# A change to a kernel

A Trainium2 kernel in Tile. Each change is traced through the code before it is run; then its result is given, and at the end why.

## The inputs

From the reference program:

~~~python
D_MODEL = 1024
BATCH = 1
SEQ = 1024
DEPTH = 1
CHUNK = 64
LEFT_CHUNKS = 8
BAND = (LEFT_CHUNKS + 1) * CHUNK
Q_BLOCK = 128
EPS = 1e-6
NEG = -1e30
A_HEADS = 8
A_HEAD_DIM = 64
A_WIDTH = A_HEADS * A_HEAD_DIM
REL_CLIP = 128
B_HEADS = 4
B_HEAD_DIM = 64
B_V_DIM = 2 * B_HEAD_DIM
B_QK_WIDTH = B_HEADS * 2 * B_HEAD_DIM
B_WIDTH = B_HEADS * B_V_DIM
T5_BUCKETS = 32
T5_MAX_DIST = 128
N_BRANCH = 2
D_FF = 2816
MIX_IN = 3 * A_WIDTH + 2 * B_QK_WIDTH + B_WIDTH + N_BRANCH * D_MODEL
SPLITS = list(np.cumsum([A_WIDTH, A_WIDTH, A_WIDTH, B_QK_WIDTH, B_QK_WIDTH, B_WIDTH]).tolist())
kernel_name = "hybrid_chunk_band_diff_attn_gated_macaron"
_drawn_inputs = setup_inputs
def setup_inputs(seed: int = 0) -> dict:
    key = jax.random.key(seed)
    ks = jax.random.split(key, 24)
    def dense(k, shape, fan_in):
        return jax.random.normal(k, shape, jnp.float32) * (fan_in ** -0.5)
    def gain(k, shape):
        return 1.0 + 0.05 * jax.random.normal(k, shape, jnp.float32)
    L = DEPTH
    return {
        "x": jax.random.normal(ks[0], (BATCH, SEQ, D_MODEL), jnp.float32),
        "ffn1_norm": gain(ks[1], (L, D_MODEL)),
        "ffn1_w_in": dense(ks[2], (L, D_MODEL, 2 * D_FF), D_MODEL),
        "ffn1_w_out": dense(ks[3], (L, D_FF, D_MODEL), D_FF),
        "mix_norm": gain(ks[4], (L, D_MODEL)),
        "w_mix_in": dense(ks[5], (L, D_MODEL, MIX_IN), D_MODEL),
        "b_gate": 0.02 * jax.random.normal(ks[6], (L, N_BRANCH * D_MODEL), jnp.float32),
        "rel_bias_a": 0.1 * jax.random.normal(ks[7], (L, A_HEADS, 2 * REL_CLIP + 1), jnp.float32),
        "lambda_q1": 0.1 * jax.random.normal(ks[8], (L, B_HEAD_DIM), jnp.float32),
        "lambda_k1": 0.1 * jax.random.normal(ks[9], (L, B_HEAD_DIM), jnp.float32),
        "lambda_q2": 0.1 * jax.random.normal(ks[10], (L, B_HEAD_DIM), jnp.float32),
        "lambda_k2": 0.1 * jax.random.normal(ks[11], (L, B_HEAD_DIM), jnp.float32),
        "subln_g": gain(ks[12], (L, B_V_DIM)),
        "t5_bias": 0.1 * jax.random.normal(ks[13], (B_HEADS, T5_BUCKETS), jnp.float32),
        "w_branch_a": dense(ks[14], (L, A_WIDTH, D_MODEL), A_WIDTH),
        "w_branch_b": dense(ks[15], (L, B_WIDTH, D_MODEL), B_WIDTH),
        "w_o": dense(ks[16], (L, D_MODEL, D_MODEL), D_MODEL),
        "ffn2_norm": gain(ks[17], (L, D_MODEL)),
        "ffn2_w_in": dense(ks[18], (L, D_MODEL, 2 * D_FF), D_MODEL),
        "ffn2_w_out": dense(ks[19], (L, D_FF, D_MODEL), D_FF),
        "final_norm": gain(ks[20], (D_MODEL,)),
    }
def setup_inputs(seed=0):
    import zlib
    import numpy as np
    out = dict(_drawn_inputs(seed))
    spreads = {}
    factors = {'b_gate': 8.0,
     'rel_bias_a': 8.0,
     'lambda_k1': 8.0,
     'lambda_q2': 8.0,
     'subln_g': 3.158,
     't5_bias': 2.675,
     'ffn2_norm': 3.146}
    for name, (base, spread) in spreads.items():
        noise = np.random.default_rng([zlib.crc32(name.encode()), seed]).standard_normal(out[name].shape)
        drawn = base * np.exp(spread * noise) if base else spread * noise
        out[name] = __import__('jax').numpy.asarray(drawn.astype(out[name].dtype))
    for name, factor in factors.items():
        out[name] = (out[name] * factor).astype(out[name].dtype)
    return out
~~~

## The kernel

This version passes the check below.

~~~python
import math
from contextlib import ExitStack
import concourse.bass as bass
import concourse.tile as tile
from concourse import mybir
from concourse.masks import make_identity
from concourse._compat import with_exitstack
F32 = mybir.dt.float32
F32R = mybir.dt.float32r
AF = mybir.ActivationFunctionType
ALU = mybir.AluOpType
PSUM = bass.MemoryType.PSUM
DRAM = bass.MemoryType.DRAM
P = 128
S = 1024
D = 1024
NT = S // P
KT = D // P
HALF = 512
FF = 2816
NF = FF // P
A_HEADS, A_DIM = 8, 64
B_HEADS, B_DIM = 4, 64
REL_CLIP = 128
EPS = 1e-6
BIG = 1e30
LAMBDA_INIT = 0.8 - 0.6 * math.exp(0.0)
QA, KA, VA, QB, KB, VB, GATE = 0, 512, 1024, 1536, 2048, 2560, 3072
T5_RUNS = [
    (-1023, -91, 15), (-90, -64, 14), (-63, -46, 13), (-45, -32, 12),
    (-31, -23, 11), (-22, -16, 10), (-15, -12, 9), (-11, -8, 8),
    (-7, -7, 7), (-6, -6, 6), (-5, -5, 5), (-4, -4, 4), (-3, -3, 3),
    (-2, -2, 2), (-1, -1, 1), (0, 0, 0), (1, 1, 17), (2, 2, 18), (3, 3, 19),
    (4, 4, 20), (5, 5, 21), (6, 6, 22), (7, 7, 23), (8, 11, 24),
    (12, 15, 25), (16, 22, 26), (23, 31, 27), (32, 45, 28), (46, 128, 29),
]
RAW, WU, TF, TT = 5, 20, 10, 4
WA = 640
EA = 768
WB = 1024
EB = 1152
@with_exitstack
def hybrid_layer_kernel(ctx, tc, x, ffn1_norm, ffn1_w_in, ffn1_w_out, mix_norm, w_mix_in,
                        b_gate, rel_bias_a, lambda_q1, lambda_k1, lambda_q2, lambda_k2,
                        subln_g, t5_bias, w_branch_a, w_branch_b, w_o, ffn2_norm,
                        ffn2_w_in, ffn2_w_out, final_norm, out):
    nc = tc.nc
    x, out = x[0], out[0]
    w_mix = w_mix_in[0]
    const = ctx.enter_context(tc.tile_pool(name="const", bufs=1))
    small = ctx.enter_context(tc.tile_pool(name="small", bufs=4))
    sb = ctx.enter_context(tc.tile_pool(name="sb", bufs=1))
    dram = ctx.enter_context(tc.tile_pool(name="dram", bufs=1, space=DRAM))
    def big(shape, name, dtype=F32R):
        return sb.tile(shape, dtype, tag="big", bufs=14, name=name)
    def raw_tile(shape, name="raw", dtype=F32):
        return sb.tile(shape, dtype, tag="raw", bufs=RAW, name=name)
    def unit(shape, name="unit"):
        return sb.tile(shape, F32R, tag="w", bufs=WU, name=name)
    def temp(shape, name="temp"):
        return sb.tile(shape, F32, tag="f", bufs=TF, name=name)
    def wtemp(shape, name, dtype=F32):
        return sb.tile(shape, dtype, tag="t", bufs=TT, name=name)
    def branch_unit(shape, name):
        return wtemp(shape, name, F32R)
    ident = const.tile([P, P], F32, name="ident")
    make_identity(nc, ident)
    neg_half = const.tile([P, 1], F32, name="neg_half")
    nc.vector.memset(neg_half, -0.5)
    def split(src, hi, lo, scale=None, on_pool=False):
        if scale is None:
            nc.scalar.copy(out=hi, in_=src)
        else:
            nc.scalar.activation(out=hi, in_=src, func=AF.Copy, scale=scale)
        h = hi.bitcast(F32)
        if scale is None:
            (nc.gpsimd if on_pool else nc.vector).tensor_tensor(out=lo, in0=src, in1=h, op=ALU.subtract)
        else:
            nc.vector.scalar_tensor_tensor(out=lo, in0=src, scalar=scale, in1=h,
                                           op0=ALU.mult, op1=ALU.subtract)
    def split_units(src, make=unit):
        hi, lo = (make(list(src.shape), n) for n in ("whi", "wlo"))
        split(src, hi, lo)
        return hi, lo
    def add(out_, a, b, op=ALU.add):
        nc.vector.tensor_tensor(out=out_, in0=a, in1=b, op=op)
    def w_cols(w, c0, n, k0=0, nk=KT):
        return w.rearrange("(k p) f -> p k f", p=P)[:, k0:k0 + nk, c0:c0 + n]
    def load(src, tile_):
        nc.sync.dma_start(out=tile_, in_=src)
        return tile_
    def move(eng, dst, src):
        eng.dma_start(out=dst.bitcast(F32), in_=src.bitcast(F32))
    def mm3(ps, a, b, first, last):
        nc.tensor.matmul(ps, a[0], b[0], start=first, stop=False)
        nc.tensor.matmul(ps, a[0], b[1], start=False, stop=False)
        nc.tensor.matmul(ps, a[1], b[0], start=False, stop=last)
    def load_gain(g):
        t = sb.tile([P, D], F32, tag="gain", bufs=1, name="gain")
        nc.scalar.dma_start(out=t, in_=g.partition_broadcast(P))
        return t
    def rstd_of(ssq, n):
        v = small.tile([P, 1], F32, tag="v", name="v")
        nc.vector.tensor_scalar(out=v, in0=ssq, scalar1=1.0 / n, scalar2=EPS,
                                op0=ALU.mult, op1=ALU.add)
        r = small.tile([P, 1], F32, tag="r", name="r")
        nc.gpsimd.tensor_tensor(out=r, in0=v, in1=neg_half, op=ALU.pow)
        return r
    def rms_row(xt, gain, dst, on_pool):
        ssq = small.tile([P, 2], F32, tag="ssq", name="ssq")
        halves = [slice(d * HALF, (d + 1) * HALF) for d in range(2)]
        for d, c in enumerate(halves):
            nc.scalar.activation(out=dst[d], in_=xt[:, c], func=AF.Square, accum_out=ssq[:, d:d + 1])
        nc.vector.tensor_tensor(out=ssq[:, 0:1], in0=ssq[:, 0:1], in1=ssq[:, 1:2], op=ALU.add)
        r = rstd_of(ssq[:, 0:1], D)
        for d, c in enumerate(halves):
            if on_pool:
                nc.scalar.activation(out=dst[d], in_=xt[:, c], func=AF.Copy, scale=r)
                nc.gpsimd.tensor_tensor(out=dst[d], in0=dst[d], in1=gain[:, c], op=ALU.mult)
            else:
                nc.vector.scalar_tensor_tensor(out=dst[d], in0=xt[:, c], scalar=r, in1=gain[:, c],
                                               op0=ALU.mult, op1=ALU.mult)
    PRODUCTS = (("A11", "B11"), ("A12", "B21"), ("S1", "T1"), ("S2", "T2"),
                ("S3", "T3"), ("S4", "B22"), ("A22", "N4"))
    U_OPS = tuple(a for a, _ in PRODUCTS)
    def new_u():
        return {n: tuple(big([P, 4, HALF], f"{n}{c}") for c in "hl") for n in U_OPS}
    def norm_pair(pr, xt, gain, u, ps, on_pool=True):
        xn = []
        for h in range(2):
            n = [temp([P, HALF], "xn") for _ in range(2)]
            rms_row(xt[h], gain, n, on_pool and pr < 3)
            xn.append(n)
        c = slice(pr * P, (pr + 1) * P)
        def block(h, d):
            tr = ps.tile([P, 4, P], F32, tag="tr", bufs=2, name="tr")
            for k in range(4):
                nc.tensor.transpose(tr[:, k, :], xn[h][d][:, k * P:(k + 1) * P], ident)
            return tr
        def put(name, src, on_pool=False):
            hi, lo = u[name]
            split(src, hi[:, :, c], lo[:, :, c], on_pool=on_pool)
        a21 = temp([P, 4, P], "a21")
        nc.scalar.copy(out=a21, in_=block(1, 0))
        a22 = block(1, 1)
        s1 = temp([P, 4, P], "s1")
        add(s1, a22, a21)
        put("A22", a22)
        a11 = block(0, 0)
        put("A11", a11)
        s2, s3, s4 = (temp([P, 4, P], f"s{n}") for n in (2, 3, 4))
        add(s2, s1, a11, ALU.subtract)
        add(s3, a11, a21, ALU.subtract)
        a12 = block(0, 1)
        put("A12", a12)
        add(s4, a12, s2, ALU.subtract)
        for n, s in (("S1", s1), ("S2", s2), ("S4", s4), ("S3", s3)):
            put(n, s, n in ("S4", "S3"))
    def weight_ops(blocks, shape):
        t = {}
        def diff(name, a, b):
            t[name] = wtemp(shape, name)
            add(t[name], a, b, ALU.subtract)
            return t[name]
        def get(name):
            if name == "T1":
                diff("T1", blocks["B12"], blocks["B11"])
            elif name == "T2":
                diff("T2", blocks["B22"], t["T1"])
            elif name == "T3":
                diff("T3", blocks["B22"], blocks["B12"])
            elif name == "N4":
                diff("N4", blocks["B21"], t["T2"])
            return split_units(t[name] if name in t else blocks[name])
        return get
    class Combine:
        def __init__(self, ps, shape, sink):
            self.ps, self.shape, self.sink, self.held = ps, shape, sink, {}
        def acc(self):
            n = math.prod(self.shape[1:])
            full = self.ps.tile([P, HALF], F32, tag="mm", bufs=6, name="prod")[:, :n]
            return full if len(self.shape) == 2 else full.rearrange("p (a b) -> p a b", a=self.shape[1])
        def after(self, m, p):
            h = self.held
            if m == 0:
                h["u"] = temp(self.shape, "u")
                nc.scalar.copy(out=h["u"], in_=p)
            elif m == 1:
                c11 = temp(self.shape, "c11")
                add(c11, p, h["u"])
                self.sink(0, 0, c11)
            elif m == 2:
                h["p5"] = p
            elif m == 3:
                add(h["u"], p, h["u"])
                h["c12"] = temp(self.shape, "c12")
                add(h["c12"], h["p5"], h["u"])
            elif m == 4:
                add(h["u"], p, h["u"])
                c22 = temp(self.shape, "c22")
                add(c22, h["p5"], h["u"])
                self.sink(1, 1, c22)
            elif m == 5:
                add(h["c12"], p, h["c12"])
                self.sink(0, 1, h["c12"])
            else:
                add(h["u"], p, h["u"])
                self.sink(1, 0, h["u"])
    def strassen_t(w, c1, c2, u, ps, make_sink, pieces=1):
        r1, r2 = (load(w_cols(w, c, P), raw_tile([P, KT, P])) for c in (c1, c2))
        get = weight_ops({"B11": r1[:, :4], "B21": r1[:, 4:], "B12": r2[:, :4], "B22": r2[:, 4:]},
                         [P, 4, P])
        n = HALF // pieces
        ops = {}
        for piece in range(pieces):
            c = slice(piece * n, (piece + 1) * n)
            ch = Combine(ps, [P, n], make_sink(piece * n, n))
            for m, (an, bn) in enumerate(PRODUCTS):
                if piece == 0:
                    ops[bn] = get(bn)
                acc = ch.acc()
                for k in range(4):
                    mm3(acc, [v[:, k, :] for v in ops[bn]], [v[:, k, c] for v in u[an]], k == 0, k == 3)
                ch.after(m, acc)
    def ffn_in(w_in, u, ps, h_d, extra=None):
        for j in range(NF):
            if j == 3 and extra:
                extra(ps)
            def make_sink(c0, n, j=j):
                keep = {}
                def sink(th, blk, ap):
                    if blk == 0:
                        nc.scalar.activation(out=ap, in_=ap, func=AF.Silu)
                    keep[th, blk] = ap
                    if (th, 0) in keep and (th, 1) in keep:
                        h = keep[th, 1]
                        nc.vector.tensor_tensor(out=h, in0=h, in1=keep[th, 0], op=ALU.mult)
                        nc.sync.dma_start(out=h_d[j][:, th * HALF + c0:th * HALF + c0 + n], in_=h)
                return sink
            strassen_t(w_in, j * P, FF + j * P, u, ps, make_sink, 2 if j == 0 else 1)
    def ffn_out(w_out, h_d, x_src, x_part, ps, finish):
        xu = [big([P, 2, D], "x", F32) for _ in range(NT // 2)]
        xs = [xu[t // 2][:, t % 2, :] for t in range(NT)]
        for t in range(NT):
            nc.scalar.dma_start(out=xs[t], in_=x_src[t])
        for g in range(NF // 2):
            last = g == NF // 2 - 1
            hs, ws = [], []
            for j in (2 * g, 2 * g + 1):
                hr = load(h_d[j], raw_tile([P, S]))
                wr = load(w_out[j * P:(j + 1) * P, :], raw_tile([P, D]))
                hs.append([split_units(hr[:, c * HALF:(c + 1) * HALF]) for c in range(2)])
                ws.append([split_units(wr[:, c * HALF:(c + 1) * HALF]) for c in range(2)])
            for t in ([4, 0, 5, 1, 6, 2, 7, 3] if last else range(NT)):
                xt = xs[t]
                if last:
                    xt = load(x_part[t], raw_tile([P, D], "xt"))
                tc_ = slice((t % 4) * P, (t % 4 + 1) * P)
                for dh in range(2):
                    c = slice(dh * HALF, (dh + 1) * HALF)
                    po = ps.tile([P, HALF], F32, tag="mm", bufs=6, name="po")
                    for n in range(2):
                        mm3(po, [v[:, tc_] for v in hs[n][t // 4]], ws[n][dh], n == 0, n == 1)
                    nc.vector.scalar_tensor_tensor(out=xt[:, c], in0=po, scalar=0.5, in1=xt[:, c],
                                                   op0=ALU.mult, op1=ALU.add)
                if last:
                    finish(t, xt)
                elif g == NF // 2 - 2:
                    nc.sync.dma_start(out=x_part[t], in_=xt)
    def drams(n, shape, name, dtype=F32):
        return [dram.tile(shape, dtype, name=f"{name}{i}") for i in range(n)]
    h_d = drams(NF, [P, S], "h")
    x_part = drams(NT, [P, D], "xp")
    x_mid = drams(NT, [P, D], "xm")
    x_mix = drams(NT, [P, D], "xx")
    q_d = drams(8, [2, P, S], "q", F32R)
    k_d = drams(8, [2, P, S], "k", F32R)
    v_d = drams(2, [S, 2 * HALF], "v", F32R)
    g_d = drams(2 * KT, [P, S], "g")
    ta_d = drams(KT, [P, S], "ta")
    diag_a = dram.tile([A_HEADS, P, EA], F32, name="diag_a")
    diag_b = dram.tile([B_HEADS, P, EB], F32, name="diag_b")
    rows = lambda a: [a[t * P:(t + 1) * P, :] for t in range(NT)]
    gsub = const.tile([P, P], F32, name="gsub")
    bg = const.tile([P, 16], F32, name="bg")
    neg_lam = const.tile([P, 1], F32, name="neg_lam")
    lams = []
    def skewed(diag, h, length, p0, p1, c0, c1):
        return bass.AP(diag.tensor, diag.offset + h * P * length + P - 1 + p0 * (length - 1) + c0,
                       [[length - 1, p1 - p0], [1, c1 - c0]])
    def setup(ps):
        def stage(shape, name):
            return sb.tile(shape, F32, tag="gain", bufs=1, name=name)
        ea = stage([A_HEADS, EA], "ea")
        n_clip = EA - (2 * REL_CLIP + 1)
        nc.scalar.dma_start(out=ea[:, n_clip:], in_=rel_bias_a[0])
        nc.vector.tensor_scalar(out=ea[:, n_clip:], in0=ea[:, n_clip:], scalar1=-1.0, scalar2=None, op0=ALU.mult)
        nc.vector.tensor_copy(out=ea[:, :n_clip], in_=ea[:, n_clip:n_clip + 1].to_broadcast([A_HEADS, n_clip]))
        nc.scalar.dma_start(out=diag_a, in_=ea.unsqueeze(1).to_broadcast([A_HEADS, P, EA]))
        tb = small.tile([B_HEADS, 32], F32, tag="tb", bufs=1, name="tb")
        nc.scalar.dma_start(out=tb, in_=t5_bias)
        for e0, e1 in ((0, EB - HALF), (EB - HALF, EB)):
            eb = stage([B_HEADS, EB - HALF], "eb")
            for lo, hi, b in T5_RUNS:
                i0, i1 = max(lo + 1023, e0), min(hi + 1024, e1)
                if i0 < i1:
                    nc.vector.tensor_scalar(out=eb[:, i0 - e0:i1 - e0],
                                            in0=tb[:, b:b + 1].to_broadcast([B_HEADS, i1 - i0]),
                                            scalar1=-1.0, scalar2=None, op0=ALU.mult)
            nc.scalar.dma_start(out=diag_b[:, :, e0:e1],
                                in_=eb[:, :e1 - e0].unsqueeze(1).to_broadcast([B_HEADS, P, e1 - e0]))
        far = small.tile([64, 64], F32, tag="far", bufs=1, name="far")
        nc.vector.memset(far, BIG)
        for diag, heads, length, w in ((diag_a, A_HEADS, EA, WA), (diag_b, B_HEADS, EB, WB)):
            for h in range(heads):
                nc.gpsimd.dma_start(out=skewed(diag, h, length, 0, 64, w - 64, w), in_=far)
                if diag is diag_a:
                    nc.gpsimd.dma_start(out=skewed(diag, h, length, 64, P, 0, 64), in_=far)
        for q, k in ((lambda_q1, lambda_k1), (lambda_q2, lambda_k2)):
            qk = []
            for v in (q, k):
                vt = small.tile([P, B_DIM], F32, tag="lv", bufs=2, name="lv")
                nc.scalar.dma_start(out=vt, in_=v[0].partition_broadcast(P))
                qk.append(vt)
            dot = small.tile([P, 1], F32, tag="dot", name="dot")
            nc.vector.tensor_tensor_reduce(out=qk[0], in0=qk[0], in1=qk[1], scale=1.0, scalar=0.0,
                                           op0=ALU.mult, op1=ALU.add, accum_out=dot)
            lams.append(dot)
        nc.scalar.dma_start(out=gsub, in_=subln_g[0].partition_broadcast(P))
        nc.vector.tensor_scalar(out=gsub, in0=gsub, scalar1=1.0 - LAMBDA_INIT, scalar2=None, op0=ALU.mult)
        bg_rows = stage([16, P], "bg_rows")
        nc.scalar.dma_start(out=bg_rows, in_=b_gate[0].rearrange("(j p) -> j p", p=P))
        trb = ps.tile([P, 4, P], F32, tag="tr", bufs=2, name="trb")
        nc.tensor.transpose(trb[:, 0, :16], bg_rows, ident[:16, :16])
        nc.vector.tensor_copy(out=bg, in_=trb[:, 0, :16])
    gain = load_gain(ffn1_norm[0])
    with tc.tile_pool(name="ps1", bufs=1, space=PSUM) as ps:
        u = new_u()
        for pr in range(4):
            xt = [raw_tile([P, D], "xt") for _ in range(2)]
            for h in (1, 0):
                (nc.sync if h else nc.scalar).dma_start(out=xt[h], in_=rows(x)[pr + 4 * h])
            norm_pair(pr, xt, gain, u, ps, False)
        ffn_in(ffn1_w_in[0], u, ps, h_d, setup)
        gain = load_gain(mix_norm[0])
        u2 = {}
        pair = {}
        def finish1(t, xt):
            if not u2:
                u2.update(new_u())
            nc.sync.dma_start(out=x_mid[t], in_=xt)
            pair[t // 4] = xt
            if t < 4:
                norm_pair(t, [pair[0], pair[1]], gain, u2, ps)
        ffn_out(ffn1_w_out[0], h_d, rows(x), x_part, ps, finish1)
        def project_v(br, c0):
            rw = [load(w_cols(w_mix, c0, HALF, 2 * r, 2), raw_tile([P, 2, HALF])) for r in range(4)]
            gets = [weight_ops({"B11": rw[q][:, :, :256], "B12": rw[q][:, :, 256:],
                                "B21": rw[2 + q][:, :, :256], "B22": rw[2 + q][:, :, 256:]},
                               [P, 2, 256]) for q in range(2)]
            def make_sink(a):
                def sink(th, blk, ap):
                    for s in range(2):
                        o = sb.tile([P, HALF], F32R, tag="f", bufs=TF, name="vo")
                        if br == 0:
                            hi = bass.AP(o.tensor, o.offset, [o.ap[0], [256, 2], [192, 2], [1, 64]])
                            lo = bass.AP(o.tensor, o[:, 64:65].offset, [o.ap[0], [256, 2], [64, 2], [1, 64]])
                            src = ap[:, s, :].rearrange("p (a b d) -> p a b d", a=2, b=2)
                        else:
                            hi, lo = (o.rearrange("p (h c d) -> p h c d", h=2, c=2)[:, :, c, :] for c in range(2))
                            src = ap[:, s, :].rearrange("p (h d) -> p h d", h=2)
                        split(src, hi, lo)
                        t = 4 * th + 2 * a + s
                        move(nc.sync, v_d[br][t * P:(t + 1) * P, blk * HALF:(blk + 1) * HALF], o)
                return sink
            ch = [Combine(ps, [P, 2, 256], make_sink(a)) for a in range(2)]
            for ms in ((0, 1, 2), (3, 4), (5, 6)):
                ops = {}
                for a in range(2):
                    for m in ms:
                        an, bn = PRODUCTS[m]
                        if a == 0:
                            ops[m] = [g(bn) for g in gets]
                        acc = ch[a].acc()
                        for s in range(2):
                            c = slice((2 * a + s) * P, (2 * a + s + 1) * P)
                            for k in range(4):
                                mm3(acc[:, s, :], [v[:, k, c] for v in u2[an]],
                                    [v[:, k % 2, :] for v in ops[m][k // 2]], k == 0, k == 3)
                        ch[a].after(m, acc)
        def qk_sink(n):
            def make_sink(c0, w):
                def sink(th, blk, ap):
                    hi = sb.tile([P, w], F32R, tag="f", bufs=TF, name="qkh")
                    lo = ap.bitcast(F32R)
                    split(ap, hi, ap, scale=-0.125 if blk == 0 else None)
                    for c, v in enumerate((hi, lo)):
                        move(nc.sync, (k_d if blk else q_d)[n][c, :, th * HALF + c0:th * HALF + c0 + w], v)
                return sink
            return make_sink
        def gate_sink(j):
            def make_sink(c0, w):
                def sink(th, blk, ap):
                    nc.scalar.activation(out=ap, in_=ap, func=AF.Sigmoid, bias=bg[:, KT * blk + j:KT * blk + j + 1])
                    nc.sync.dma_start(out=g_d[KT * blk + j][:, th * HALF + c0:th * HALF + c0 + w], in_=ap)
                return sink
            return make_sink
        for n in range(8):
            q0, k0 = (QA, KA) if n < 4 else (QB, KB)
            strassen_t(w_mix, q0 + (n % 4) * P, k0 + (n % 4) * P, u2, ps, qk_sink(n), 1 if n else 2)
            if n < 2:
                project_v(n, (VA, VB)[n])
        for j in range(KT):
            strassen_t(w_mix, GATE + j * P, GATE + D + j * P, u2, ps, gate_sink(j))
    ys = []
    with tc.tile_pool(name="ps2", bufs=1, space=PSUM) as ps:
        e1, e2 = (small.tile([P, 1], F32, tag="le", bufs=2, name="le") for _ in range(2))
        nc.scalar.activation(out=e1, in_=lams[0], func=AF.Exp)
        nc.scalar.activation(out=e2, in_=lams[1], func=AF.Exp)
        nc.vector.tensor_tensor(out=e2, in0=e2, in1=e1, op=ALU.subtract)
        nc.vector.tensor_scalar(out=neg_lam, in0=e2, scalar1=-LAMBDA_INIT, scalar2=None, op0=ALU.add)
        def load_qkv(n):
            qs, ks = big([P, 2, S], "qs"), big([P, 2, S], "ks")
            for h in range(2):
                for c in range(2):
                    half = slice(64 * (h ^ c), 64 * (h ^ c) + 64)
                    move(nc.sync, qs[half, h, :], q_d[n][c, 64 * h:64 * h + 64, :])
            for c in range(2):
                move(nc.sync, ks[64 * c:64 * c + 64], k_d[n][0].rearrange("(h p) s -> p h s", p=64))
            kl = big([P, 2, S], "kl")
            move(nc.sync, kl[:, 0, :], k_d[n][1])
            vt = big([P, NT, 256], "vt")
            move(nc.sync, vt, v_d[n // 4].rearrange("(t p) c -> p t c", p=P)[:, :, (n % 4) * 256:(n % 4 + 1) * 256])
            return qs, ks, kl, vt
        def scores(qkv, h, i, k0, w):
            qs, ks, kl, _ = qkv
            n = 1 if w <= HALF else 2
            wc = w // n
            sc = ps.tile([P, 2, HALF], F32, tag="sc", bufs=2, name="sc")
            r, c = slice(64 * h, 64 * h + 64), slice(i * P, (i + 1) * P)
            for m in range(n):
                kc = slice(k0 + m * wc, k0 + (m + 1) * wc)
                nc.tensor.matmul(sc[:, m, :wc], qs[:, h, c], ks[:, h, kc], start=True, stop=False)
                nc.tensor.matmul(sc[:, m, :wc], qs[r, h, c], kl[r, 0, kc], start=False, stop=True)
            return sc[:, :n, :wc], n
        def softmax(sc, n, nb, dst, rs):
            mn = small.tile([P, 1], F32, tag="mn", name="mn")
            d3 = dst.rearrange("p (n w) -> p n w", n=n)
            nc.vector.tensor_tensor_reduce(out=d3, in0=sc, in1=nb.rearrange("p (n w) -> p n w", n=n),
                                           scale=1.0, scalar=3e38, op0=ALU.add, op1=ALU.min, accum_out=mn)
            nc.scalar.activation(out=dst, in_=dst, func=AF.Exp, bias=mn, scale=-1.0, accum_out=rs)
        def transpose_p(blocks):
            pt = ps.tile([P, 4, P], F32, tag="pt", bufs=2, name="pt")
            for b, p in enumerate(blocks):
                nc.tensor.transpose(pt[:, b, :], p, ident)
            return split_units(pt[:, :len(blocks), :].rearrange("p b q -> p (b q)"))
        def bias_rows(dst, diag, h, length, w):
            nc.sync.dma_start(out=dst, in_=skewed(diag, h, length, 0, P, 0, w))
        def run(jobs, filler=None):
            live = []
            for step, job in enumerate(list(jobs) + [None] * 4):
                for g in [job] + live[::-1] if job else live[::-1]:
                    next(g, None)
                live = (live + [job] if job else live)[-4:]
        def jobs_a(pr):
            ctx_ = {}
            def job(sb_, h):
                if not ctx_:
                    ctx_["qkv"] = load_qkv(pr)
                    ctx_["y"] = big([P, 2, S], "y")
                    ys.append(ctx_["y"])
                    ctx_["nb"] = big([P, 2, S], "nb", F32)
                    for hh in range(2):
                        bias_rows(ctx_["nb"][:, hh, :WA], diag_a, 2 * pr + hh, EA, WA)
                qkv, y, nb = (ctx_[n] for n in ("qkv", "y", "nb"))
                vt = qkv[3]
                i0, i1 = 2 * sb_, 2 * sb_ + 1
                first = [max(0, i - 4) for i in (i0, i1)]
                slots = [(kb, s) for kb in range(first[1], i0 + 1) for s in range(2)]
                if first[0] < first[1]:
                    slots.append((first[0], 0))
                slots.append((i1, 1))
                pms = []
                for s, i in enumerate((i0, i1)):
                    w = (i - first[s] + 1) * P
                    sc, n = scores(qkv, h, i, first[s] * P, w)
                    pm = raw_tile([P, D], "pm")[:, :w]
                    rs = small.tile([P, 1], F32, tag="rs", name="rs")
                    softmax(sc, n, nb[:, h, WA - w:WA], pm, rs)
                    ri = small.tile([P, 1], F32, tag="ri", name="ri")
                    nc.vector.reciprocal(out=ri, in_=rs)
                    nc.gpsimd.tensor_tensor(out=pm, in0=pm, in1=ri.to_broadcast([P, w]), op=ALU.mult)
                    pms.append(pm)
                yield
                yield
                pts = []
                for u0 in range(0, len(slots), 4):
                    pts.append(transpose_p([pms[s][:, (kb - first[s]) * P:(kb - first[s] + 1) * P]
                                            for kb, s in slots[u0:u0 + 4]]))
                yield
                pv = ps.tile([P, 256], F32, tag="pv", bufs=2, name="pv")
                b = 0
                while b < len(slots):
                    kb, s = slots[b]
                    nq = 2 if b + 1 < len(slots) and slots[b + 1][0] == kb else 1
                    o = (b % 4) * P
                    for c in range(2):
                        nc.tensor.matmul(pv[:, s * P:(s + nq) * P], vt[:, kb, 128 * h:128 * h + 128],
                                         pts[b // 4][c][:, o:o + nq * P], start=(b == 0 and c == 0),
                                         stop=(b + nq == len(slots) and c == 1))
                    b += nq
                if h == 0:
                    ctx_["ysum"] = temp([P, 256], "ysum")
                ysum = ctx_["ysum"]
                rh, rl = slice(64 * h, 64 * h + 64), slice(64 - 64 * h, 128 - 64 * h)
                nc.scalar.copy(out=ysum[rh, :], in_=pv[rl, :])
                nc.vector.tensor_tensor(out=ysum[rh, :], in0=pv[rh, :], in1=ysum[rh, :], op=ALU.add)
                if h == 1:
                    c = slice(sb_ * 256, (sb_ + 1) * 256)
                    split(ysum, y[:, 0, c], y[:, 1, c], on_pool=True)
            return [job(sb_, h) for sb_ in range(4) for h in range(2)]
        def branch_a():
            for jj in range(KT // 2):
                wr = load(w_cols(w_branch_a[0], jj * 256, 256, 0, 4), sb.tile([P, 4, 256], F32, tag="gain", bufs=1, name="wa"))
                for j in (2 * jj, 2 * jj + 1):
                    w = split_units(wr[:, :, (j % 2) * P:(j % 2 + 1) * P], branch_unit)
                    for n in range(2):
                        c = slice(n * HALF, (n + 1) * HALF)
                        gl = load(g_d[j][:, c], temp([P, HALF], "gl"))
                        pb = ps.tile([P, HALF], F32, tag="pv", bufs=2, name="pb")
                        for k in range(4):
                            mm3(pb, [v[:, k, :] for v in w], [ys[k][:, v, c] for v in range(2)], k == 0, k == 3)
                        nc.vector.tensor_tensor(out=gl, in0=pb, in1=gl, op=ALU.mult)
                        nc.sync.dma_start(out=ta_d[j][:, c], in_=gl)
                        yield
        def jobs_b(hb, filler):
            ctx_ = {}
            def job(i):
                if not ctx_:
                    ctx_["qkv"] = load_qkv(4 + hb)
                    ctx_["y"] = big([P, 2, S], "y")
                    ys.append(ctx_["y"])
                    ctx_["nb"] = ctx_["qkv"][2][:, 1, :].bitcast(F32)
                    bias_rows(ctx_["nb"], diag_b, hb, EB, WB)
                qkv, y, nb = (ctx_[n] for n in ("qkv", "y", "nb"))
                vt = qkv[3]
                w = (i + 1) * P
                pr, rs = [], []
                for r in range(2):
                    sc, n = scores(qkv, r, i, 0, w)
                    pm = raw_tile([P, WB], "pm")[:, :w]
                    s_ = small.tile([P, 1], F32, tag="rs", name="rs")
                    softmax(sc, n, nb[:, WB - w:], pm, s_)
                    pr.append(pm)
                    rs.append(s_)
                r1, r2 = (small.tile([P, 1], F32, tag="ri", name="ri") for _ in range(2))
                nc.vector.reciprocal(out=r1, in_=rs[0])
                nc.vector.reciprocal(out=r2, in_=rs[1])
                nc.vector.scalar_tensor_tensor(out=r2, in0=r2, scalar=neg_lam, in1=rs[0],
                                               op0=ALU.mult, op1=ALU.mult)
                nc.scalar.activation(out=pr[1], in_=pr[1], func=AF.Copy, scale=r2)
                nc.gpsimd.tensor_tensor(out=pr[0], in0=pr[0], in1=pr[1], op=ALU.add)
                yield
                yield
                pts = []
                for b0 in range(0, i + 1, 4):
                    pts.append(transpose_p([pr[0][:, b * P:(b + 1) * P] for b in range(b0, min(b0 + 4, i + 1))]))
                if i % 2:
                    next(filler, None)
                yield
                pv = ps.tile([P, 256], F32, tag="pv", bufs=2, name="pv")
                for kb in range(i + 1):
                    c = slice((kb % 4) * P, (kb % 4 + 1) * P)
                    pt = pts[kb // 4]
                    nc.tensor.matmul(pv, pt[0][:, c], vt[:, kb, :], start=kb == 0, stop=False)
                    nc.tensor.matmul(pv[:, 0:P], pt[1][:, c], vt[:, kb, 0:P], start=False, stop=kb == i)
                o1 = temp([P, P], "o1")
                nc.scalar.activation(out=o1, in_=pv[:, P:], func=AF.Copy, scale=r1)
                nc.vector.scalar_tensor_tensor(out=o1, in0=pv[:, 0:P], scalar=r1, in1=o1,
                                               op0=ALU.mult, op1=ALU.add)
                sq = temp([P, P], "sq")
                ssq = small.tile([P, 1], F32, tag="ssqb", name="ssq")
                nc.vector.tensor_tensor_reduce(out=sq, in0=o1, in1=o1, scale=1.0, scalar=0.0,
                                               op0=ALU.mult, op1=ALU.add, accum_out=ssq)
                rr = rstd_of(ssq, P)
                nc.vector.scalar_tensor_tensor(out=o1, in0=o1, scalar=rr, in1=gsub,
                                               op0=ALU.mult, op1=ALU.mult)
                yield
                tr = ps.tile([P, 4, P], F32, tag="pt", bufs=2, name="try")
                nc.tensor.transpose(tr[:, 0, :], o1, ident)
                c = slice(i * P, (i + 1) * P)
                split(tr[:, 0, :], y[:, 0, c], y[:, 1, c])
            return [job(i) for i in range(NT)]
        jobs = []
        for pr in range(4):
            jobs += jobs_a(pr)
        filler = branch_a()
        for hb in range(4):
            jobs += jobs_b(hb, filler)
        run(jobs)
        for _ in filler:
            pass
    with tc.tile_pool(name="ps3", bufs=1, space=PSUM) as ps:
        def cols(v, g):
            return v.rearrange("p (h c) -> p h c", h=2)[:, :, g * 256:(g + 1) * 256]
        m0 = [big([P, 4, HALF], f"m0{c}") for c in "hlhl"]
        m1 = [big([P, 4, HALF], f"m0{c}") for c in "hlhl"]
        ms = [[], []]
        for jj in range(KT // 2):
            wr = load(w_cols(w_branch_b[0], jj * 256, 256, 0, 4), raw_tile([P, 4, 256]))
            for j in (2 * jj, 2 * jj + 1):
                w = split_units(wr[:, :, (j % 2) * P:(j % 2 + 1) * P], branch_unit)
                for g in range(2):
                    gl = load(cols(g_d[KT + j], g), temp([P, 2, 256], "gl"))
                    ta = load(cols(ta_d[j], g), temp([P, 2, 256], "tA"))
                    pb = ps.tile([P, HALF], F32, tag="mm", bufs=6, name="pb").rearrange("p (h c) -> p h c", h=2)
                    for k in range(4):
                        mm3(pb, [v[:, k, :] for v in w], [cols(ys[4 + k][:, v, :], g) for v in range(2)],
                            k == 0, k == 3)
                    nc.vector.tensor_tensor(out=gl, in0=pb, in1=gl, op=ALU.mult)
                    nc.vector.tensor_tensor(out=gl, in0=gl, in1=ta, op=ALU.add)
                    m = ([m0[2 * (j // 4) + c][:, j % 4, :] for c in range(2)] if g == 0 else
                         [m1[2 * (j // 4) + c][:, j % 4, :] for c in range(2)])
                    split(gl.rearrange("p h c -> p (h c)"), *m)
                    ms[g].append(m)
        gain = load_gain(ffn2_norm[0])
        u3 = None
        for g in range(2):
            toks = [2 * g + 4, 2 * g, 2 * g + 5, 2 * g + 1]
            xt = {t: load(x_mid[t], raw_tile([P, D], "xt")) for t in toks}
            for dh in range(2):
                c = slice(dh * HALF, (dh + 1) * HALF)
                for group in ([toks] if (g, dh) != (1, 1) else [toks[:2], toks[2:]]):
                    po = {t: ps.tile([P, HALF], F32, tag="mm", bufs=6, name="po") for t in group}
                    for k in range(KT):
                        w = split_units(load(w_o[0][k * P:(k + 1) * P, c], wtemp([P, HALF], "wr")))
                        for t in group:
                            n = 2 * (t // 4) + t % 2
                            mm3(po[t], [v[:, n * P:(n + 1) * P] for v in ms[g][k]], w, k == 0, k == KT - 1)
                    for t in group:
                        nc.vector.tensor_tensor(out=xt[t][:, c], in0=po[t], in1=xt[t][:, c], op=ALU.add)
                        if dh == 1:
                            nc.sync.dma_start(out=x_mix[t], in_=xt[t])
                            if t < 4:
                                if u3 is None:
                                    u3 = new_u()
                                norm_pair(t, [xt[t], xt[t + 4]], gain, u3, ps)
        ffn_in(ffn2_w_in[0], u3, ps, h_d)
        gain_f = load_gain(final_norm)
        def finish2(t, xt):
            o = raw_tile([P, D], "o")
            rms_row(xt, gain_f, [o[:, :HALF], o[:, HALF:]], False)
            nc.sync.dma_start(out=out[t * P:(t + 1) * P, :], in_=o)
        ffn_out(ffn2_w_out[0], h_d, x_mix, x_part, ps, finish2)
_INS = ['x', 'ffn1_norm', 'ffn1_w_in', 'ffn1_w_out', 'mix_norm', 'w_mix_in', 'b_gate', 'rel_bias_a',
        'lambda_q1', 'lambda_k1', 'lambda_q2', 'lambda_k2', 'subln_g', 't5_bias', 'w_branch_a',
        'w_branch_b', 'w_o', 'ffn2_norm', 'ffn2_w_in', 'ffn2_w_out', 'final_norm']
_OUTS = [((1, S, D), 'float32')]
def kernel(**inputs):
    import numpy as _np
    import concourse.bacc as _bacc
    import concourse.tile as _tile
    from concourse import mybir as _mybir
    from concourse.bass_utils import run_bass_kernel_spmd as _run
    nc = _bacc.Bacc("TRN2", target_bir_lowering=False, num_devices=1)
    arrays, args = {}, []
    for name in _INS:
        a = _np.ascontiguousarray(inputs[name])
        arrays[f"in_{name}_dram"] = a
        args.append(nc.dram_tensor(f"in_{name}_dram", a.shape, _mybir.dt.from_np(a.dtype), kind="ExternalInput").ap())
    for i, (shape, dtype) in enumerate(_OUTS):
        dt = _mybir.dt.from_np(_np.dtype(dtype))
        args.append(nc.dram_tensor(f"out_{i}_dram", shape, dt, kind="ExternalOutput").ap())
    with _tile.TileContext(nc, schedule_with_timeline_sim=True) as tc:
        hybrid_layer_kernel(tc, *args)
    r = _run(nc, [arrays], core_ids=[0])
    got = tuple(r.results[0][f"out_{i}_dram"] for i in range(len(_OUTS)))
    return got[0]
~~~

## The check

Each version is built for the chip and then run in the instruction-level simulator with its race detector on. The run must end, and the outputs must be finite and agree with the reference within bounds. A version can fail by a data race, a semaphore race, a deadlock, NaN or inf, wrong values, a read of memory that it has not written, or a refusal by the build. The simulator fills memory that was never written with NaN and refuses most reads of bytes that still belong to an earlier tile. Tile gives a tile its slot at its first write; tiles of one tag take their slots in the order in which the code first writes them, while other ready work may be reordered; a deadlock over slots is found when the kernel is built.

## Change 1, to the kernel above

~~~diff
--- before.py
+++ after.py
@@ -35,6 +35,7 @@
     (12, 15, 25), (16, 22, 26), (23, 31, 27), (32, 45, 28), (46, 128, 29),
 ]
 RAW, WU, TF, TT = 5, 20, 10, 4
+FP = 4
 WA = 640
 EA = 768
 WB = 1024
@@ -143,12 +144,12 @@
         a21 = temp([P, 4, P], "a21")
         nc.scalar.copy(out=a21, in_=block(1, 0))
         a22 = block(1, 1)
-        s1 = temp([P, 4, P], "s1")
+        s1 = wtemp([P, 4, P], "s1")
         add(s1, a22, a21)
         put("A22", a22)
         a11 = block(0, 0)
         put("A11", a11)
-        s2, s3, s4 = (temp([P, 4, P], f"s{n}") for n in (2, 3, 4))
+        s2, s3, s4 = (wtemp([P, 4, P], f"s{n}") for n in (2, 3, 4))
         add(s2, s1, a11, ALU.subtract)
         add(s3, a11, a21, ALU.subtract)
         a12 = block(0, 1)
@@ -237,7 +238,7 @@
                         nc.vector.tensor_tensor(out=h, in0=h, in1=keep[th, 0], op=ALU.mult)
                         nc.sync.dma_start(out=h_d[j][:, th * HALF + c0:th * HALF + c0 + n], in_=h)
                 return sink
-            strassen_t(w_in, j * P, FF + j * P, u, ps, make_sink, 2 if j == 0 else 1)
+            strassen_t(w_in, j * P, FF + j * P, u, ps, make_sink, FP if j == 0 else 1)
     def ffn_out(w_out, h_d, x_src, x_part, ps, finish):
         xu = [big([P, 2, D], "x", F32) for _ in range(NT // 2)]
         xs = [xu[t // 2][:, t % 2, :] for t in range(NT)]
@@ -407,7 +408,7 @@
             return make_sink
         for n in range(8):
             q0, k0 = (QA, KA) if n < 4 else (QB, KB)
-            strassen_t(w_mix, q0 + (n % 4) * P, k0 + (n % 4) * P, u2, ps, qk_sink(n), 1 if n else 2)
+            strassen_t(w_mix, q0 + (n % 4) * P, k0 + (n % 4) * P, u2, ps, qk_sink(n), 1 if n else FP)
             if n < 2:
                 project_v(n, (VA, VB)[n])
         for j in range(KT):
~~~

### Trace

1. The hunks in order.
   - A constant `FP = 4` is added.
   - In `norm_pair`, `s1`, `s2`, `s3`, `s4` move from `temp` (tag "f", 10 slots) to `wtemp` (tag "t", `TT` = 4 slots). Shape [P,4,P] F32 is unchanged, 2 KiB per partition.
   - `ffn_in` passes `FP` pieces for j == 0 in place of 2.
   - The q/k loop passes `FP` pieces for n == 0 in place of 2.

2. Names and space. `FP` is module level and is not rebound in the kernel. `wtemp(shape, name, dtype=F32)` accepts the call. Other "t" tiles are `weight_ops` differences [P,4,P] or [P,2,256] F32, `branch_unit` tiles [P,4,P] F32R, and "wr" [P,HALF]: all 2 KiB. The slot maximum does not grow.

3. Does the "t" ring deadlock inside one `norm_pair`? First writes run s1, s2, s3, s4: four tiles for four slots. Last reads: s1 by `put("S1")`, s2 by `add(s4...)` and `put("S2")`, s4 and s3 by their puts. Each needs only u tiles and the "tr" ring. Pair pr+1's s1 takes s1's slot after `put("S1")` of pair pr, which depends on nothing from pair pr+1. Closed for consecutive pairs.

4. "tr" has two slots. Order: block(1,0), block(1,1), block(0,0), block(0,1). block(0,0) needs a21's copy done. block(0,1) needs a22 released, by `add(s1, a22, a21)` and `put("A22", a22)`; neither waits on a12. The next pair's first block needs a11 released: readers are put A11, s2 and s3, with t slots free as in step 3. Closed.

5. Who else holds "t" while norm_pair runs? In the first phase nothing precedes. In `ffn_out` with `finish1`, earlier "t" tiles are T1, T2, T3, N4 of j = 21, whose readers are the splits into "w" and the differences T2 and N4; those finish before the `ffn_out` units, in "w" order. After the last norm_pair, T1 of the projection waits for the S1 put into u2. No held tile crosses.

6. The w_o phase interleaves "wr" tiles in "t" with norm_pair. In (g, dh) = (1,1) the groups are `toks[:2]`, then `toks[2:]`. For group [6,2], eight "wr" are loaded, split and consumed, then norm_pair(2) writes s1..s4, then group [7,3] loads its "wr" tiles into slots freed by the puts. For g = 0, dh = 1 all four toks finish, then norm_pair(0), norm_pair(1). Does norm_pair wait on a later "wr"? Its inputs are `xt`, complete from po, and u3 tiles.

7. u3 is 14 "big" tiles, first written in g = 0. The big ring has 14 slots: m0 (4), m1 (4), ys (8, of which ys[4..7] live). u3's names are A11, A12, S1, S2, S3, S4, A22, h and l each. Slots held by m1 (4) are read until g = 1's last matmul. Fourteen new tiles need all slots, so the last four first-written u3 tiles must wait for m1. The first-write order in norm_pair(0) is A22, A11, A12 (6 tiles), S1, S2 (10), S4, S3. So `put("S4")` and `put("S3")` of pair 0 wait for `m1`, that is for g = 1 matmuls with `ms[1]`.

8. What do those matmuls need? Each `w` comes from `split_units(load(..., wtemp([P, HALF], "wr")))`: "t" slots. Pair 0's s3 and s4 sit in two "t" slots until their puts. Pair 1's s1, s2, s3, s4 come next in tag order. s1 and s2 of pair 1 take the slots of pair 0's s1 and s2. Pair 1's s3 then needs a slot, with pair 0's s3, s4 held and pair 1's s1, s2 in place.

9. Does pair 1's s1, s2 free up? `put("S1")`, `put("S2")` write existing u3 tiles, but `put("S2")` follows; s2 of pair 1 is also read by `add(s4, a12, s2)`, so s2 stays until s4 is written. Pair 1's s1 frees after its put; s3 takes that slot. s4 then needs a slot: pair 0's s3, s4, pair 1's s2, s3 are held. s2 waits on s4, s3 on `put("S3")`, whose tile waits for m1.

10. m1 waits for g = 1's matmuls, whose "wr" loads come after pair 1's s4 in tag order. So s4 (pair 1) → pair 0's s3/s4 puts → m1 release → g = 1 "wr" loads → s4's slot. That is a cycle. Could the u3 tiles land without m1? ys[4..7] and nb-type tiles and m0 are released by then: m0 is read only for g = 0 (`ms[0]`), so 10 slots are free, and the four of m1 are not. With `temp` the ten "f" slots were disjoint from "wr", so this path did not close.

11. Remaining places: n = 128 with four pieces. `acc` slices [:, :128], h_d columns `th * HALF + c0`, c0 = 0..384, cover all 512. `ops` is filled at piece 0, 7 products × 2 = 14 "w" tiles ≤ 20. Temps per piece stay u, c11, c12, c22. `qk_sink` uses w = 128 likewise. `setup` runs at j == 3. These close.

12. The forecast is a slot deadlock in the w_o phase, found at the build: pair 1's s4 in tag "t" against pair 0's S4/S3 units in tag "big", held behind m1. It holds on every schedule, since both orders come from the code. Nothing else was found to fail earlier.

Verdict before the run: it deadlocks (chance of passing: 4 in 100).

### Result

The version deadlocked.

~~~text
DeadlockException: Deadlock detected!
Tile gain_19468 (needed by I-19469, InstDMACopy from kernel.py::101) is waiting for a slot of tag 'gain' (without tag= or offset=, a tile's tag is its name) of pool 'sb' (bufs=1); all of that tag's slots are held by gain_14883.
Tile raw_15865 (needed by I-15866, InstDMACopy from kernel.py::91) is waiting for a slot of tag 'raw' (without tag= or offset=, a tile's tag is its name) of pool 'sb' (bufs=5); all of that tag's slots are held by raw_15863, xt_15359, xt_15361, xt_15363, xt_15365.
Tile S4h_15207 (needed by I-15279, InstTensorCopy from kernel.py::73) is waiting for a slot of tag 'big' of pool 'sb' (bufs=14); all of that tag's slots are held by A11h_15197, A11l_15198, A12h_15199, A12l_15200, A22h_15209, A22l_15210, S1h_15201, S1l_15202, S2h_15203, S2l_15204, m0h_14503, m0h_14505, m0l_14504, m0l_14506.
Tile s4_15340 (needed by I-15350, InstTensorTensor from kernel.py::87) is waiting for a slot of tag 't' of pool 'sb' (bufs=4); all of that tag's slots are held by s2_15338, s3_15263, s3_15339, s4_15264.
If the tiles on a line above must be live at the same time, raise bufs= for their tag or give some of them another tag.
  line 675, in kernel: with _tile.TileContext(nc, schedule_with_timeline_sim=True) as tc:
~~~

## Trying a fix

Step 10 found this cycle: `s4_15340` waits in "t" behind `s3_15263`, `s4_15264`, `s3_15339` and `s2_15338`, while `S4h_15207` waits in "big" behind ten u3 tiles and four "m0" tiles, which are `m1`. The tuple line is at fault: both s3 and s4 must leave "t".

~~~diff
--- before.py
+++ after.py
@@ -150,5 +150,6 @@
         a11 = block(0, 0)
         put("A11", a11)
-        s2, s3, s4 = (wtemp([P, 4, P], f"s{n}") for n in (2, 3, 4))
+        s2 = wtemp([P, 4, P], "s2")
+        s3, s4 = (temp([P, 4, P], f"s{n}") for n in (3, 4))
         add(s2, s1, a11, ALU.subtract)
         add(s3, a11, a21, ALU.subtract)
~~~

s1 and s2 need only u3 tiles that exist and s4's write, so they free "t" for the last "wr" loads and `m1` ends. In "f", pairs 0 and 1 park four tiles; pair 2 adds four xn, a21 and s3, ten in all, and its s4 takes a transposed xn's slot. Space totals stay as they were. The risk left is a fault from the four pieces that the deadlock hid; they cover every column with the same rings, so it weighs little. Chance of passing: 90 in 100.

The patched version passed the check.

The run confirms that the deadlock is gone and that four pieces pass in the simulator, the patched version not having been run on a chip. The patch cures the fault but gives up the move of s3 and s4. "both s3 and s4 must leave" is false by count: with one kept, pair 2 still gets two slots for s1 and s2, and one is left for "wr". No run tested either alone.

## Why change 1 failed

The rule comes from the check: a tile gets its slot at its first write, and the first writes of one tag keep code order. A tile that waits in a full ring therefore holds back every later tile of that tag, even one that would free the ring. Before the change, s1 to s4 were `temp` tiles in "f", apart from `wtemp([P, HALF], "wr")` in "t", so the last `w_o` loads never queued behind them.

On a chip. The build stops while the instructions are being ordered, so no program exists and nothing reaches a chip.

The trace in hindsight. The forecast was right, by the real cause. Steps 7 to 10 decided it.

Step 3 is false for u3: it says "Closed for consecutive pairs", while pairs 0 and 1 are where the ring jams; step 9 overturned it.

Step 6 is false where it says "all four toks finish, then norm_pair(0), norm_pair(1)". In the loop norm_pair(0) follows t = 0, before the `add` into `xt` for toks 5 and 1. Its account of group [7,3] is false in part too: the S4 and S3 puts wait for `m1`, which that group's matmuls read, so those puts can free no slot for its first four "wr" tiles.

Step 10's choice of `m1` over `m0` is right. The message's names do not separate them, but `m0` is read only through `ms[0]`, whose matmuls end before pair 1's s2 can be written.

The build stop settled nothing about the values of the four-piece calls of step 11. The patched version keeps them and passed, which agrees with that step.

To carry over. When temporaries move to another tag, look for a consumer that must wait for a slot of a second ring, then check whether releasing that ring needs later tiles of the new tag; count the tiles held across every call that comes before that release, not within one.
